# A change to a kernel

A Trainium2 kernel in raw Bass. Each change is traced through the code before it is run; then its result is given, and at the end why.

## The inputs

From the reference program:

~~~python
D_MODEL = 1024
BATCH = 1
SEQ = 512
DEPTH = 1
CHUNK = 64
SSD_HEADS = 8
SSD_HEAD_DIM = 64
SSD_WIDTH = SSD_HEADS * SSD_HEAD_DIM
SSD_GROUPS = 2
SSD_STATE = 128
CONV_WIDTH = 4
XBC_WIDTH = SSD_WIDTH + 2 * SSD_GROUPS * SSD_STATE
HGRN_HEADS = 4
HGRN_HEAD_DIM = 128
HGRN_WIDTH = HGRN_HEADS * HGRN_HEAD_DIM
HGRN_BLOCK = 32
MIX_WIDTH = SSD_WIDTH + HGRN_WIDTH
IN_WIDTH = SSD_WIDTH + XBC_WIDTH + SSD_HEADS + 4 * HGRN_WIDTH
N_EXPERT_GROUPS = 4
EXPERTS_PER_GROUP = 4
N_EXPERTS = N_EXPERT_GROUPS * EXPERTS_PER_GROUP
TOP_K = 2
EXPERT_DIM = 256
EPS = 1e-6
kernel_name = "hymba_ssd_hgrn2_hmoe_trunk"
_drawn_inputs = setup_inputs
def setup_inputs(seed: int = 0) -> dict:
    key = jax.random.key(seed)
    ks = jax.random.split(key, 24)
    f32 = jnp.float32
    nrm = lambda k, shp, sc: jax.random.normal(k, shp, f32) * sc
    dt0 = jnp.exp(jax.random.uniform(ks[5], (DEPTH, SSD_HEADS), f32, math.log(1e-3), math.log(1e-1)))
    return {
        "x": nrm(ks[0], (BATCH, SEQ, D_MODEL), 1.0),
        "norm_mix_w": 1.0 + nrm(ks[1], (DEPTH, D_MODEL), 0.02),
        "w_in": nrm(ks[2], (DEPTH, D_MODEL, IN_WIDTH), D_MODEL ** -0.5),
        "conv_w": nrm(ks[3], (DEPTH, CONV_WIDTH, XBC_WIDTH), CONV_WIDTH ** -0.5),
        "conv_b": nrm(ks[4], (DEPTH, XBC_WIDTH), 0.02),
        "dt_bias": dt0 + jnp.log(-jnp.expm1(-dt0)),
        "a_log": jnp.log(jax.random.uniform(ks[6], (DEPTH, SSD_HEADS), f32, 1.0, 16.0)),
        "d_skip": 1.0 + nrm(ks[7], (DEPTH, SSD_HEADS), 0.1),
        "ssd_norm_w": 1.0 + nrm(ks[8], (DEPTH, SSD_WIDTH), 0.02),
        "hgrn_lb_logits": nrm(ks[9], (DEPTH, HGRN_WIDTH), 0.1),
        "hgrn_norm_w": 1.0 + nrm(ks[10], (DEPTH, HGRN_WIDTH), 0.02),
        "w_out": nrm(ks[11], (DEPTH, MIX_WIDTH, D_MODEL), MIX_WIDTH ** -0.5),
        "norm_ffn_w": 1.0 + nrm(ks[12], (DEPTH, D_MODEL), 0.02),
        "router_group": nrm(ks[13], (DEPTH, D_MODEL, N_EXPERT_GROUPS), D_MODEL ** -0.5),
        "router_expert": nrm(ks[14], (DEPTH, D_MODEL, N_EXPERTS), D_MODEL ** -0.5),
        "w_gate": nrm(ks[15], (DEPTH, N_EXPERTS, D_MODEL, EXPERT_DIM), D_MODEL ** -0.5),
        "w_up": nrm(ks[16], (DEPTH, N_EXPERTS, D_MODEL, EXPERT_DIM), D_MODEL ** -0.5),
        "w_down": nrm(ks[17], (DEPTH, N_EXPERTS, EXPERT_DIM, D_MODEL), EXPERT_DIM ** -0.5),
        "final_norm_w": 1.0 + nrm(ks[18], (D_MODEL,), 0.02),
    }
def setup_inputs(seed=0):
    import zlib
    import numpy as np
    out = dict(_drawn_inputs(seed))
    spreads = {}
    factors = {'ssd_norm_w': 3.103, 'hgrn_norm_w': 3.097, 'norm_ffn_w': 2.897, 'final_norm_w': 2.906}
    for name, (base, spread) in spreads.items():
        noise = np.random.default_rng([zlib.crc32(name.encode()), seed]).standard_normal(out[name].shape)
        drawn = base * np.exp(spread * noise) if base else spread * noise
        out[name] = __import__('jax').numpy.asarray(drawn.astype(out[name].dtype))
    for name, factor in factors.items():
        out[name] = (out[name] * factor).astype(out[name].dtype)
    return out
~~~

## The kernel

This version passes the check below. Parts that the changes do not touch are left out, as marked.

~~~python
from contextlib import ExitStack
import concourse.bass as bass
from concourse import mybir
ALU = mybir.AluOpType
ACT = mybir.ActivationFunctionType
AX_X = mybir.AxisListType.X
F32 = mybir.dt.float32
F32R = mybir.dt.float32r
BF16 = mybir.dt.bfloat16
F16 = mybir.dt.float16
I32 = mybir.dt.int32
U32 = mybir.dt.uint32
P = 128
UNIT = 2048
EPS = 1e-6
BLK = 32
# ... lines 17 to 21 left out
        self.eng, self.sem, self.n = eng, sem, 0
# ... lines 23 to 26 left out
    def link(self, ins):
        self.mark(ins)
        self.eng.wait_ge(self.sem, self.n)
    def sync(self, n=None):
        self.eng.wait_ge(self.sem, self.n if n is None else n)
def trunk(nc, x, norm_mix_w, w_units, w_dt, conv_w, conv_b, dt_bias, a_log, d_skip, ssd_norm_w, hgrn_lb_logits,
          hgrn_norm_w, norm_ffn_w, router_group, router_expert, w_gate_up, w_down, final_norm_w, out):
    _, T, D = x.shape
    TT = T // P
    KD = D // P
    CONV = conv_w.shape[1]
    SH = dt_bias.shape[1]
    SW = ssd_norm_w.shape[1]
# ... lines 40 to 43 left out
    GS = 2
    HPG = SH // GS
    GW = SW // GS
    MT = (SW + HW) // P
    G = router_group.shape[2]
    NE = w_gate_up.shape[0]
    EG = NE // G
    FE = w_gate_up.shape[3] // KD
    assert T == 512 and D == 1024 and XBC == SW + 2 * GS * P and HPG * P == 512 and FE == 256
    UC = UNIT // KD
# ... lines 54 to 58 left out
    units = [(kind, first[kind] + n * UC) for kind, n in
             (("f", 0), ("f", 1), ("x", 0), ("x", 1), ("q", 0), ("x", 2), ("q", 1), ("i", 0), ("i", 1), ("z", 0),
              ("x", 3), ("z", 1), ("g", 0), ("g", 1))]
    n_in = len(units)
    units += [("o", j * UC) for j in range(D // UC)]
    n_front = len(units)
    groups = []
    unit_end = []
    for kind, _ in units:
        groups += [(kind, {"f": "act", "i": "act", "x": "conv"}.get(kind, "dve"))] * 2
        unit_end.append(len(groups))
    def evacuated(g):
        who = groups[g][1]
        return who, sum(w == who for _, w in groups[:g + 1])
    n_in_groups = unit_end[n_in - 1]
    unit_no = {}
    for n, (kind, _) in enumerate(units):
# ... lines 76 to 78 left out
    order = [("dt", 0), ("unit", U["f"][0]), ("dt_tokens", 0), ("unit", U["f"][1]), ("cum", 0),
# ... lines 80 to 89 left out
             ("unit", (U["g"][1], (1,))), ("ssd_out", 3), ("hg_norm", 0), ("gate", 3)]
    order = [(what, (n, (0, 1)) if what == "unit" and isinstance(n, int) else n) for what, n in order]
    CONSTS = 6
    RAW = 3
# ... lines 94 to 99 stand in the diff
            return ctx.enter_context(nc.sbuf_tensor(name, shape, dt))
        def sem(name):
            return ctx.enter_context(nc.semaphore(name))
        raw = sb("raw", [P, RAW, UNIT])
        wh = sb("wh", [P, SPL, UNIT], F32R)
        wl = sb("wl", [P, SPL, UNIT], F32R)
# ... lines 106 to 113 stand in the diff
        upto = sb("upto", [P, P])
        negm = sb("negm", [P, P], BF16)
        blockm = sb("blockm", [P, P])
        rows = sb("rows", [P, P])
# ... lines 118 to 125 left out
        st = sb("st", [P, 6, 24])
        dec = sb("dec", [P, 2, HH])
        hidh = sb("hidh", [P, FE], F32R)
        hidl = sb("hidl", [P, FE], F32R)
        eps = sb("eps", [P, 2])
# ... lines 131 to 136 stand in the diff
            ofs[0] += n
            return arena[:, a:a + n]
# ... lines 139 to 143 left out
        xs = part(TT * SW).rearrange("p (t n) -> p t n", t=TT)
        bct = part(4 * T).rearrange("p (j n) -> p j n", j=4)
        btok = part(TT * GS * P).rearrange("p (t n) -> p t n", t=TT)
# ... lines 147 to 153 stand in the diff
        sct = part(2 * W).rearrange("p (b n) -> p b n", b=2)
# ... lines 155 to 162 stand in the diff
        xw = arena[:, conv0 + 1536:conv0 + 2048]
        sg = q
        sz = X[:, :, 0:SW]
        xres = arena[:, TT * D:2 * TT * D].rearrange("p (t n) -> p t n", t=TT)
        ofs[0] = 0
        raw_a = [raw[:, 0, :], raw[:, 1, :]]
        raw_b = [raw[:, 2, :], part(UNIT)]
        raw_c = [part(UNIT)]
        ofs[0] = 2 * TT * D
        raw_c += [part(UNIT)]
# ... lines 173 to 182 stand in the diff
        iota1 = part(P)
        iotai = part(P).bitcast(I32)
# ... lines 185 to 191 stand in the diff
        slot = part(2 * TT).rearrange("p (c t) -> p c t", c=2)
        mb = part(TT * NE // 2).bitcast(BF16).rearrange("p (t n) -> p t n", t=TT)
        before = part(P // 2).bitcast(BF16)
        onesb = part(P // 2).bitcast(BF16)
        gix = part(NE).bitcast(I32)
        six = part(NE).bitcast(I32)
# ... lines 198 to 204 stand in the diff
        bank = [ctx.enter_context(nc.psum_tensor(f"bank{i}", [P, 512], F32)) for i in range(8)]
        x_in = [sem(f"x_in{i}") for i in range(TT)]
# ... lines 207 to 212 left out
        pool_step = sem("pool_step")
# ... lines 214 to 216 left out
        std_ok = sem("std_ok")
# ... lines 218 to 226 left out
        grp = sem("grp")
        ev_act = sem("ev_act")
        ev_dve = sem("ev_dve")
# ... lines 230 to 266 left out
        yz_ok = sem("yz_ok")
# ... lines 268 to 275 stand in the diff
        bc2_in = sem("bc2_in")
        bc3_in = sem("bc3_in")
        h2_st = sem("h2_st")
# ... lines 279 to 287 stand in the diff
        e2_ok = sem("e2_ok")
# ... lines 289 to 294 left out
        g_tr = sem("g_tr")
# ... lines 296 to 298 left out
        whb_ok = sem("whb_ok")
        whc_ok = sem("whc_ok")
        wla_ok = sem("wla_ok")
        wlb_ok = sem("wlb_ok")
# ... lines 303 to 305 left out
        sil_ok = sem("sil_ok")
        hid_ok = sem("hid_ok")
# ... lines 308 to 318 left out
        ra_in, rb_in, rc_in = ([sem(f"{n}{b}") for b in range(WSETS)] for n in ("ra_in", "rb_in", "rc_in"))
# ... lines 320 to 326 stand in the diff
        MOST = (T + CAP - 1) // CAP
        IN_SET = [(NE - w + WSETS - 1) // WSETS for w in range(WSETS)]
        PER_Y = NE // YB
# ... lines 330 to 338 left out
        def y_free(eng, r, e, first_round):
            if e >= YB or not first_round:
                eng.wait_ge(sca_out[e % YB], (r * PER_Y + e // YB) * 16)
        def front_src(u):
            kind, c = units[u]
            return w_units[((co if kind == "o" else 0) + c) // UC]
        def split_by(eng, u):
            if u < SPL:
                eng.wait_ge(wlp_ok, u + 1)
            else:
                eng.wait_ge(wl_ok, u - SPL + 1)
        block = ctx.enter_context(nc.Block())
        @block.sync
        def _(sp):
# ... lines 353 to 386 left out
            def load_b(e):
                sp.dma_start(raw_b[e % WSETS], w_gate_up[e, 1]).then_inc(rb_in[e % WSETS], 16)
            def load_c(e):
                sp.dma_start(raw_c[e % WSETS], w_down[e]).then_inc(rc_in[e % WSETS], 16)
            def sp_round(r, base, first_round=False):
                for e in range(WSETS if first_round else 0, NE + 1):
                    held = base + e - WSETS + 1 if e >= WSETS else base
                    if e < NE:
                        sp.wait_ge(wla_ok, held * 2)
                        load_a(e)
                    if e - 1 >= (WSETS if first_round else 0):
                        before_c = base + e - WSETS if e > WSETS else base
                        sp.wait_ge(wlc_ok, before_c * 2)
                        load_c(e - 1)
                    if e < NE:
                        sp.wait_ge(wlb_ok, held * 2)
# ... lines 403 to 411 left out
            split_by(sp, n_in + 3)
            load_b(0)
# ... lines 414 to 420 stand in the diff
                sp.wait_ge(sca_out[j], n * (16 * PER_Y))
            for tt in range(TT):
                for c in range(2):
                    sp.dma_start(pairs[tt][:, c, :], pairs_dram[c * T + tt * P:c * T + (tt + 1) * P, :])\
                        .then_inc(pair_in[tt][c], 16)
            for tt in range(TT):
                sp.wait_ge(fin_ok, tt + 1)
                sp.dma_start(out[0, tt * P:(tt + 1) * P, :], xres[:, tt, :]).then_inc(out_st, 16)
            sp.wait_ge(out_st, 16 * TT)
        @block.gpsimd
        def _(pool):
            ch = Chain(pool, pool_step)
            gp = nc.gpsimd
            gp.memset(eps[:, 0:1], EPS)
            gp.memset(eps[:, 1:2], 4 * EPS).then_inc(eps_ok, 1)
# ... lines 436 to 442 left out
            for m in (ident, identb):
                gp.affine_select(out=m[:, :], in_=m[:, :], compare_op=ALU.not_equal, fill=1.0, base=0,
                                 pattern=[[-1, P]], channel_multiplier=1)
            gp.affine_select(out=upto[:, :], in_=upto[:, :], compare_op=ALU.is_ge, fill=0.0, base=0,
                             pattern=[[1, P]], channel_multiplier=-1)
            gp.affine_select(out=negm[:, :], in_=negm[:, :], compare_op=ALU.is_ge, fill=NEG, base=0,
                             pattern=[[1, P]], channel_multiplier=-1)
            ch.link(gp.affine_select(out=blockm[:, :], in_=blockm[:, :], compare_op=ALU.is_ge, fill=0.0, base=0,
                                     pattern=[[1, P]], channel_multiplier=-1))
            bm = blockm[:, :].rearrange("p (n c) -> p n c", c=BLK)
            gp.affine_select(out=bm, in_=bm, compare_op=ALU.is_ge, fill=0.0, base=0,
                             pattern=[[-BLK, P // BLK], [0, BLK]], channel_multiplier=1)
            gp.memset(reset[:, 0, :].rearrange("p (n c) -> p n c", c=BLK)[:, :, 0:1], 0.0)
            gp.memset(sct[:, :, :], 0.0)
            gp.memset(reset[:, 1, :].rearrange("p (n c) -> p n c", c=P)[:, :, 0:1], 0.0).then_inc(const_ok, 1)
            pool.wait_ge(dtw_h, 1)
            gp.tensor_tensor(dtwl[:, :], dtw[:, :], dtwh[:, :].bitcast(F32), ALU.subtract).then_inc(dtw_l, 1)
            for u in range(SPL):
                pool.wait_ge(wh_ok, u + 1)
                gp.tensor_tensor(wl[:, u % SPL, :], raw[:, u % RAW, :], wh[:, u % SPL, :].bitcast(F32),
                                 ALU.subtract).then_inc(wlp_ok, 1)
            for n in range(2):
                pool.wait_ge(mixw_in, 32)
                pool.wait_ge(ev_dve, evacuated(unit_end[U["g"][n]] - 1)[1])
                c = slice(n * UC, (n + 1) * UC)
                gp.tensor_tensor(sg[:, :, c], sg[:, :, c],
                                 bc[:, SW + n * UC:SW + (n + 1) * UC].unsqueeze(1).broadcast_to([P, TT, UC]),
                                 ALU.mult).then_inc(gw_ok, 1)
# ... lines 471 to 479 stand in the diff
            gp.tensor_copy(tokc, iotai[:, 0:2 * TT].rearrange("p (t i) -> p t i", i=2))
            gp.affine_select(out=before, in_=before, compare_op=ALU.is_ge, fill=0.0, base=-1, pattern=[[1, P]],
                             channel_multiplier=-1).then_inc(moe_mem, 1)
# ... lines 483 to 493 stand in the diff
                                      bounds_check=T - 1, oob_is_err=False).then_inc(gat_in[j], 16)
            def split_a(step, e):
                b = e % WSETS
                for h in range(2):
                    c = slice(h * UNIT // 2, (h + 1) * UNIT // 2)
                    pool.wait_ge(wha_ok, step * 2 + (h + 1))
                    gp.tensor_tensor(wl[:, 0, c], raw_a[b][:, c], wh[:, 0, c].bitcast(F32),
                                     ALU.subtract).then_inc(wla_ok, 1)
# ... lines 502 to 511 left out
            def pool_round(r, base, first_round=False):
# ... lines 513 to 519 left out
                for e in range(NE):
                    if e + 2 < NE:
                        split_a(base + e + 2, e + 2)
                    if e + HGB < NE:
# ... lines 524 to 535 stand in the diff
            return cvx[:, jj % 2, :] if jj < 4 else bct[:, jj - 4, :]
        def h4(ap):
            return ap.rearrange("p (m s c) -> p m s c", s=2, c=BLK)
        @block.scalar
        def _(act):
# ... lines 541 to 543 left out
            def round_unit(u):
                act.wait_ge(raw_in[u % RAW], 16 * (u // RAW + 1))
                if u >= SPL:
                    act.wait_ge(grp, unit_end[u - SPL])
                sc.activation(wh[:, u % SPL, :], raw[:, u % RAW, :], ACT.Copy).then_inc(wh_ok, 1)
            def root(dst, sums, scale, e=0):
                return sc.activation(dst, sums, ACT.Sqrt, scale=scale, bias=eps[:, e:e + 1])
            def round_turned(done, tt):
                for i in (2 * tt, 2 * tt + 1):
                    act.wait_ge(tr_ok, done + i + 1)
                    half = i % 2
                    dst = acth[:, :].rearrange("p (k t) -> p k t", k=KD)[:, 4 * half:4 * half + 4, tt * P:(tt + 1) * P]
                    sc.activation(dst, bank[i][:, :].rearrange("p (k t) -> p k t", k=4), ACT.Copy).then_inc(ah_ok, 1)
            act.wait_ge(eps_ok, 1)
            root(hidh[:, 0:1], eps[:, 0:1], 1.0)
            for tt in range(TT):
                act.wait_ge(x_in[tt], 16)
                ch.link(sc.activation(arena[:, tt * D:(tt + 1) * D], X[:, tt, :], ACT.Square,
                                      accum_out=st[:, 0, tt:tt + 1]))
# ... lines 563 to 573 left out
            for what, n in order:
                if what == "unit":
                    n, parts = n
                    kind, c = units[n]
                    for j in parts:
# ... lines 579 to 596 left out
                        elif kind in "gz":
# ... lines 598 to 603 left out
                            sc.activation(gate[:, k % 2, :], bank[g % 2][:, :], ACT.Tanh,
                                          scale=0.5).then_inc(gt_th, 1)
# ... lines 606 to 608 left out
                elif what == "decay":
                    act.wait_ge(hc_ok, 2)
                    act.wait_ge(ev_act, 4)
                    for hd in range(HH):
                        last = sc.activation(lf[:, :, hd * P:(hd + 1) * P], kk[:, :, hd * P:(hd + 1) * P], ACT.Ln,
                                             scale=lb[:, 1, hd:hd + 1], bias=lb[:, 0, hd:hd + 1])
# ... lines 615 to 654 left out
                elif what == "hg_out":
# ... lines 656 to 659 left out
                    sc.activation(sq, bank[5][:, :], ACT.Square).then_inc(hg_sq, 1)
                elif what == "conv_t":
# ... lines 662 to 665 left out
                    sc.activation(dst, src, ACT.Copy).then_inc(cv_ev, 1)
# ... lines 667 to 669 left out
                elif what == "gate":
# ... lines 671 to 673 left out
                    for gr in range(GS):
                        last = sc.activation(gsq[:, (n * GS + gr) * GW:(n * GS + gr + 1) * GW],
                                             X[:, n, gr * GW:(gr + 1) * GW], ACT.Square,
                                             accum_out=st[:, 3, 16 + n * GS + gr:17 + n * GS + gr])
                    ch.link(last)
                elif what == "hg_norm":
                    act.wait_ge(hg_ev, TT)
                    root(st[:, 5, 0:16], st[:, 3, 0:16], 4.0 / P, 1).then_inc(std_ok, 1)
# ... lines 682 to 709 stand in the diff
                act.wait_ge(ra_in[e % WSETS], set_uses(r, e) * 16)
                for c in halves((0, 1)):
                    sc.activation(wh[:, 0, c], raw_a[e % WSETS][:, c], ACT.Copy).then_inc(wha_ok, 1)
            def round_b(r, e, which=(0, 1)):
                act.wait_ge(rb_in[e % WSETS], set_uses(r, e) * 16)
                for c in halves(which):
                    sc.activation(wh[:, 1, c], raw_b[e % WSETS][:, c], ACT.Copy).then_inc(whb_ok, 1)
            def round_c(r, base, e):
                act.wait_ge(dn, (base + e) * 2 + 2)
# ... lines 719 to 725 stand in the diff
            sc.activation(r4[:, 1], r4[:, 0], ACT.Exp).then_inc(ge_ok, 1)
            act.wait_ge(e2_in, 1)
            sc.activation(r1[:, 4], r1[:, 3], ACT.Exp).then_inc(e2_ok, 1)
            ch.link(sc.activation(dec[:, 0, 0:1], ident[:, 0:1], ACT.Silu))
            def round_tokens(step, b):
                for h in range(2):
                    act.wait_ge(g_tr, step * 2 + (h + 1))
                    sc.activation(gth[b][:, h * 512:(h + 1) * 512], bank[2 + h][:, :], ACT.Copy).then_inc(gh_ok, 1)
            def act_expert(r, base, e, first_round):
                step, b = base + e, e % 2
                if e + 1 < NE:
                    round_tokens(step + 1, 1 - b)
# ... lines 738 to 744 stand in the diff
                sc.activation(hidh[:, :], bank[4][:, 0:FE], ACT.Copy).then_inc(hh_ok, 1)
# ... lines 746 to 752 left out
                sc.activation(ysb[e % YB][:, 0:512], bank[5][:, :], ACT.Copy).then_inc(y0_ok, 1)
# ... lines 754 to 772 left out
        def _(dve):
            ve = nc.vector
            ch = Chain(dve, dve_step)
            def rest_turned(done, tt):
                for i in (2 * tt, 2 * tt + 1):
                    dve.wait_ge(ah_ok, done + i + 1)
                    half = i % 2
# ... lines 780 to 807 left out
            for what, n in order:
                if what == "unit":
                    n, parts = n
                    kind, c = units[n]
# ... lines 812 to 983 left out
                elif what == "ssd_out":
# ... lines 985 to 1005 left out
                    ve.tensor_tensor(sz[:, i, :], sz[:, i, :], yt, ALU.mult).then_inc(yz_ok, 1)
                    if i + 1 < TT:
# ... lines 1008 to 1012 left out
                        ve.tensor_tensor(hs, hs, bank[7][:, :], ALU.add).then_inc(hs_ok, 1)
                elif what == "hg_norm":
                    dve.wait_ge(std_ok, TT + 1)
# ... lines 1016 to 1018 left out
            dve.wait_ge(std_ok, TT + 2)
            ch.link(ve.reciprocal(st[:, 1, 16:24], st[:, 5, 16:24]))
            for tt in range(TT):
                if tt:
                    hg_normed(tt)
                for gr in range(GS):
                    c = slice(gr * GW, (gr + 1) * GW)
                    ins = ve.scalar_tensor_tensor(X[:, tt, c], X[:, tt, c],
                                                  st[:, 1, 16 + tt * GS + gr:17 + tt * GS + gr],
                                                  bc[:, c], ALU.mult, ALU.mult)
                ins.then_inc(yg_ok, 1)
# ... lines 1030 to 1052 stand in the diff
                c = slice(units[u][1], units[u][1] + UC)
                if u > n_in and u + SPL - 1 < n_front:
# ... lines 1055 to 1075 stand in the diff
                ch.link(ve.tensor_tensor(w, eq, prio.unsqueeze(1).broadcast_to([P, TT, 4]), ALU.mult))
                ch.link(ve.tensor_reduce(wm, w, AX_X, ALU.max))
                ch.link(ve.tensor_tensor(hot, w, wm.unsqueeze(2).broadcast_to([P, TT, 4]), ALU.is_equal))
            lgg = lg[:, :, 0:G]
# ... lines 1080 to 1082 left out
            ve.tensor_tensor(r4[:, 0], lgg, r1[:, 0].unsqueeze(2).broadcast_to([P, TT, G]),
                             ALU.subtract).then_inc(ge_in, 1)
# ... lines 1085 to 1090 left out
            ve.tensor_tensor(r1[:, 3], r1[:, 2], r1[:, 1], ALU.subtract).then_inc(e2_in, 1)
# ... lines 1092 to 1125 left out
            def rest_tokens(step, b):
                for h in range(2):
                    c = slice(h * 512, (h + 1) * 512)
                    dve.wait_ge(gh_ok, step * 2 + (h + 1))
                    ve.tensor_tensor(gtl[b][:, c], bank[2 + h][:, :], gth[b][:, c].bitcast(F32),
                                     ALU.subtract).then_inc(gl_ok, 1)
            def split_b(step, e):
                b = e % WSETS
                for h in range(2):
                    c = slice(h * UNIT // 2, (h + 1) * UNIT // 2)
                    dve.wait_ge(whb_ok, step * 2 + (h + 1))
                    ve.tensor_tensor(wl[:, 1, c], raw_b[b][:, c], wh[:, 1, c].bitcast(F32),
                                     ALU.subtract).then_inc(wlb_ok, 1)
            def split_c(step, e, h):
                c = slice(h * UNIT // 2, (h + 1) * UNIT // 2)
                dve.wait_ge(whc_ok, step * 2 + (h + 1))
                ve.tensor_tensor(wcl[:, c], raw_c[e % WSETS][:, c], wch[:, c].bitcast(F32),
                                 ALU.subtract).then_inc(wlc_ok, 1)
            def dve_expert(r, base, e, first_round):
                step, b = base + e, e % 2
                if e + 1 < NE:
                    rest_tokens(step + 1, 1 - b)
# ... lines 1148 to 1154 stand in the diff
                ve.tensor_tensor(hidl[:, :], bank[4][:, 0:FE], hidh[:, :].bitcast(F32), ALU.subtract).then_inc(hl_ok, 1)
                if e + 1 < NE:
                    split_b(step + 1, e + 1)
                dve.wait_ge(dn, step * 2 + 4)
                y_free(dve, r, e, first_round)
                ve.tensor_copy(ysb[e % YB][:, 512:1024], bank[6][:, :]).then_inc(y1_ok, 1)
            def dve_round(r, base, first_round=False):
                if not first_round:
                    for j in range(YB):
                        dve.wait_ge(sca_out[j], r * (16 * PER_Y))
                    ve.tensor_scalar(iota1, iota1, float(CAP), None, ALU.add).then_inc(next_ok, 1)
# ... lines 1166 to 1175 stand in the diff
            for freed, n in AHEAD_DVE:
# ... lines 1177 to 1206 left out
        def _(pe):
            te = nc.tensor
# ... lines 1209 to 1234 left out
            def unit(u, g, parts=(0, 1)):
                kind, _ = units[u]
                if u == n_in:
                    turn_mixed(0)
                split_by(pe, u)
                uh = wh[:, u % SPL, :].rearrange("p (k n) -> p k n", k=KD)
                ul = wl[:, u % SPL, :].rearrange("p (k n) -> p k n", k=KD)
                for j in parts:
                    if g >= 2:
                        who, cnt = evacuated(g - 2)
                        pe.wait_ge({"act": ev_act, "dve": ev_dve, "conv": cv_acc}[who], cnt)
                    if kind in "fqx":
                        c = slice(j * P, (j + 1) * P)
                        terms = []
                        for k in range(KD):
                            terms += [(uh[:, k, c], ak[:, k, :]), (uh[:, k, c], al[:, k, :]),
                                      (ul[:, k, c], ak[:, k, :])]
                        ins = products(bank[g % 2][:, :], terms)
                    else:
                        for h in range(2):
                            tt = 2 * j + h
                            t = slice(tt * P, (tt + 1) * P)
                            if u == n_in:
                                if tt + 1 < TT:
                                    turn_mixed(tt + 1)
                                pe.wait_ge(al_ok, 2 * TT + 2 * tt + 2)
                            terms = []
                            for k in range(KD):
                                terms += [(ak[:, k, t], uh[:, k, :]), (ak[:, k, t], ul[:, k, :]),
                                          (al[:, k, t], uh[:, k, :])]
                            ins = products(bank[g % 2][:, h * UC:(h + 1) * UC], terms)
                    ins.then_inc(grp, 1)
                    g += 1
                return g
# ... lines 1269 to 1273 left out
            for what, n in order:
# ... lines 1275 to 1372 left out
                elif what == "ssd_out":
# ... lines 1374 to 1384 left out
                    for gr in range(GS if i else 0):
                        t = slice(i * P, (i + 1) * P)
                        ins = te.matmul(bank[6][:, gr * GW:(gr + 1) * GW], bct[:, GS + gr, t],
                                        hs[:, gr * GW:(gr + 1) * GW], start=True, stop=True)
                    ins.then_inc(ss_y, 1)
                    for gr in range(GS if i + 1 < TT else 0):
                        ins = te.matmul(bank[7][:, gr * GW:(gr + 1) * GW], btok[:, i, gr * P:(gr + 1) * P],
# ... lines 1392 to 1431 stand in the diff
            for tt in range(TT + 1):
# ... lines 1433 to 1447 left out
            def turn_tokens(r, base, e):
                step, j = base + e, e % HGB
                pe.wait_ge(gat_in[j], (r * (NE // HGB) + e // HGB + 1) * 16)
                pe.wait_ge(gl_ok, step * 2 + 2)
                for half in range(2):
# ... lines 1453 to 1455 left out
                    ins.then_inc(g_tr, 1)
# ... lines 1457 to 1519 left out
def kernel(**inputs):
# ... lines 1521 to 1533 left out
    ne, _, fe2 = both.shape
# ... lines 1535 to 1548 left out
~~~

## The check

Each version is built for the chip and then run in the instruction-level simulator with its race detector on. The run must end, and the outputs must be finite and agree with the reference within bounds. A version can fail by a data race, a semaphore race, a deadlock, NaN or inf, wrong values, a read of memory that it has not written, or a refusal by the build. The simulator fills memory that was never written with NaN and refuses most reads of bytes that still belong to an earlier tile.

## Change 1, to the kernel above

~~~diff
--- before.py
+++ after.py
@@ -94,6 +94,8 @@
     SPL = 2
     WSETS = 3
     HGB = 4
+    HROW = D + 4
+    NL = G + NE
     YB = 4
     with ExitStack() as ctx:
         def sb(name, shape, dt=F32):
@@ -106,8 +108,9 @@
         acth = sb("acth", [P, KD * T], F32R)
         actl = sb("actl", [P, KD * T], F32R)
         bc = sb("bc", [P, D])
-        X = sb("X", [P, TT, D])
-        arena = sb("arena", [P, 23552])
+        Xf = sb("X", [P, HGB * HROW])
+        X = Xf[:, 0:TT * D].rearrange("p (t n) -> p t n", t=TT)
+        arena = sb("arena", [P, 22528])
         ident = sb("ident", [P, P])
         identb = sb("identb", [P, P], BF16)
         ones = sb("ones", [P, P])
@@ -131,6 +134,8 @@
         gate = sb("gate", [P, 2, 2 * UC])
         rt = sb("rt", [P, KD, G + NE])
         reset = sb("reset", [P, 2, T], BF16)
+        rth = sb("rth", [P, KD, 2 * NL], F32R)
+        turn2 = sb("turn2", [P, 2, UC], F32R)
         ofs = [0]
         def part(n):
             a = ofs[0]
@@ -147,7 +152,6 @@
         conv0 = ofs[0]
         cvx = part(2 * T).rearrange("p (b n) -> p b n", b=2)
         acc = part(2 * T).rearrange("p (b n) -> p b n", b=2)
-        yt = part(T)
         hg0 = ofs[0]
         b32, b128, ep, en, x32, x64, ke = (part(W) for _ in range(7))
         qb = part(2 * W).rearrange("p (b n) -> p b n", b=2)
@@ -155,8 +159,8 @@
         ket = part(W)
         S = part(W)
         sq = part(W)
-        hs = part(SW)
-        assert ofs[0] <= 23552
+        hs, yt = S, x32
+        assert ofs[0] <= 22528
         gsq = arena[:, hg0:hg0 + 4 * W]
         E = arena[:, conv0:conv0 + SH * P]
         xdt = arena[:, conv0 + 1024:conv0 + 1536]
@@ -173,10 +177,11 @@
         raw_a += [part(UNIT)]
         raw_b += [part(UNIT)]
         raw_c += [part(UNIT)]
-        hg = [X[:, j, :] for j in range(HGB)]
-        h2t = part(2 * D).rearrange("p (b n) -> p b n", b=2)
-        ysb = [h2t[:, 0, :], h2t[:, 1, :], part(D), part(D)]
-        onehot = part(2 * TT * P // 2).bitcast(F16).rearrange("p (c t s) -> p c t s", c=2, t=TT)
+        hg = [Xf[:, j * HROW:(j + 1) * HROW] for j in range(HGB)]
+        ysb = [part(D) for _ in range(YB)]
+        turnh = [hidh[:, :], turn2[:, 0, :]]
+        turnl = [hidl[:, :], turn2[:, 1, :]]
+        onehot = gate[:, 0, :].bitcast(F16).rearrange("p (c t s) -> p c t s", c=2, t=TT)
         vals = part(2 * TT * NE).bitcast(F16).rearrange("p (c t i e) -> p c t i e", c=2, t=TT, i=2)
         sil = part(FE)
         hid = part(FE)
@@ -185,7 +190,11 @@
         tokc = part(2 * TT).rearrange("p (t i) -> p t i", i=2)
         prio = part(EG)
         lg = part(TT * (G + NE)).rearrange("p (t n) -> p t n", t=TT)
-        lgf = h2t[0:G + NE, 0, 0:T]
+        lgf = ysb[0][0:2 * NL, 0:T]
+        sqs = arena[:, ofs[0] - YB * D:ofs[0]]
+        sel = part(NL)
+        rs = part(4 * TT).rearrange("p (t n) -> p t n", n=4)
+        ss = part(TT * D // UC).rearrange("p (t u) -> p t u", t=TT)
         r4 = part(12 * TT * 4).rearrange("p (i t n) -> p i t n", i=12, t=TT)
         r1 = part(12 * TT).rearrange("p (i t) -> p i t", i=12)
         r16 = part(6 * TT * NE).rearrange("p (i t n) -> p i t n", i=6, t=TT)
@@ -198,7 +207,7 @@
         rnd = part(4)
         rounds = part(1).bitcast(I32)
         pairs = [arena[:, a:a + 2 * D].rearrange("p (c n) -> p c n", c=2) for a in (0, 2 * D, 8 * D, 10 * D)]
-        assert ofs[0] <= 23552
+        assert ofs[0] <= 22528
         wch, wcl = acth[:, 0:UNIT], actl[:, 0:UNIT]
         gth = [acth[:, UNIT + b * D:UNIT + (b + 1) * D] for b in range(2)]
         gtl = [actl[:, UNIT + b * D:UNIT + (b + 1) * D] for b in range(2)]
@@ -268,8 +277,6 @@
         yg_ok = sem("yg_ok")
         mixw_in = sem("mixw_in")
         gw_ok = sem("gw_ok")
-        h2_evb = sem("h2_evb")
-        lg_t = sem("lg_t")
         eps_ok = sem("eps_ok")
         lb_exp = sem("lb_exp")
         lg_c = sem("lg_c")
@@ -279,9 +286,16 @@
         rt_in = sem("rt_in")
         moe_mem = sem("moe_mem")
         h2_ok = sem("h2_ok")
-        h2_tr = sem("h2_tr")
-        h2_ev = sem("h2_ev")
         lg_mm = sem("lg_mm")
+        sq_ok = sem("sq_ok")
+        rs_ok = sem("rs_ok")
+        rth_ok = sem("rth_ok")
+        rtl_ok = sem("rtl_ok")
+        tk_ok = sem("tk_ok")
+        tkh_ok = sem("tkh_ok")
+        tkl_ok = sem("tkl_ok")
+        rk_ok = sem("rk_ok")
+        zero_ok = sem("zero_ok")
         ge_in = sem("ge_in")
         ge_ok = sem("ge_ok")
         e2_in = sem("e2_in")
@@ -320,7 +334,7 @@
         gat_in = [sem(f"gat_in{j}") for j in range(HGB)]
         sca_out = [sem(f"sca_out{j}") for j in range(YB)]
         pair_in = [[sem(f"pair_in{t}_{c}") for c in range(2)] for t in range(TT)]
-        h2_dram = nc.dram_tensor("h2_dram", (T, D), F32, kind="Internal").ap()
+        h2_dram = nc.dram_tensor("h2_dram", (T, HROW), F32, kind="Internal").ap()
         pairs_dram = nc.dram_tensor("pairs_dram", (2 * T, D), F32, kind="Internal").ap()
         AHEAD_DVE = ((gl_ok, 2), (hl_ok, 1), (hid_ok, 1), (y1_ok, 1))
         CAP = 112
@@ -414,7 +428,7 @@
             load_b(2)
             load_c(2)
             sp_round(0, 0, True)
-            sp.wait_ge(h2_ok, TT)
+            sp.wait_ge(h2_ok, 2 * (n_front - n_in))
             sp.dma_start(bc[:, :], final_norm_w[None, :].broadcast_to([P, D])).then_inc(bc3_in, 16)
             n = later_rounds(sp, sp_round)
             for j in range(YB):
@@ -471,9 +485,14 @@
             pool.wait_ge(yg_ok, TT)
             gp.memset(onesb, 1.0)
             gp.memset(before, 1.0)
+            gp.memset(rs, 0.0)
+            gp.memset(sel, 0.0)
             for i in range(EG):
                 gp.memset(prio[:, i:i + 1], float(EG - i))
             ch.link(gp.iota(iotai, [[1, P]], base=1, channel_multiplier=0))
+            for first_row in (0, NL):
+                ch.link(gp.affine_select(out=sel, in_=sel, compare_op=ALU.not_equal, fill=1.0, base=-first_row,
+                                         pattern=[[-1, NL]], channel_multiplier=1))
             ch.link(gp.tensor_copy(iota1, iotai))
             ch.link(gp.iota(iotai[:, 0:2 * TT].rearrange("p (t i) -> p t i", i=2), [[P, TT], [T, 2]], base=-NO_SLOT,
                             channel_multiplier=1))
@@ -483,11 +502,11 @@
             def gather(base, e, first_round):
                 j = e % HGB
                 if e >= HGB:
-                    pool.wait_ge(g_tr, (base + e - HGB + 1) * 2)
+                    pool.wait_ge(hid_ok, base + e - HGB + 2)
                 elif first_round:
                     pool.wait_ge(tab_ok, 1)
                 else:
-                    pool.wait_ge(g_tr, base * 2)
+                    pool.wait_ge(hid_ok, base + 1)
                 pool.sem_inc(pool_tick, 1)
                 gp.indirect_dma_start(hg[j][0:CAP, :], None, h2_dram,
                                       bass.IndirectOffsetOnAxis(ap=gix[0:CAP, e:e + 1], axis=0),
@@ -524,12 +543,9 @@
                         gather(base, e + HGB, first_round)
                     scatter(r, base, e)
             split_a(0, 0)
-            for h in range(2):
-                c = slice(h * UNIT // 2, (h + 1) * UNIT // 2)
-                pool.wait_ge(whb_ok, h + 1)
-                gp.tensor_tensor(wl[:, 1, c], raw_b[0][:, c], wh[:, 1, c].bitcast(F32),
-                                 ALU.subtract).then_inc(wlb_ok, 1)
-            pool.wait_ge(h2_st, 16 * TT)
+            pool.wait_ge(h2_st, 16 * (n_front - n_in + 1))
+            gp.memset(Xf[:, :].rearrange("p (j n) -> p j n", j=HGB)[:, :, D:D + 1], 0.0).then_inc(zero_ok, 1)
+            pool.wait_ge(zero_ok, 1)
             pool_round(0, 0, True)
             later_rounds(pool, pool_round)
         def conv_at(jj):
@@ -682,28 +698,24 @@
             root(st[:, 5, 16:24], st[:, 3, 16:24], 1.0 / GW, 1).then_inc(std_ok, 1)
             for tt in range(TT):
                 round_turned(2 * TT, tt)
-            for u in range(n_in, n_front):
-                if u + SPL < n_front:
-                    round_unit(u + SPL)
-            def turned_half(tt):
-                act.wait_ge(h2_tr, 2 * tt + 2)
-                act.wait_ge(lg_t, tt - 1)
-                sc.activation(h2t[:, tt % 2, 512:1024], bank[3 + 2 * (tt % 2)][:, :], ACT.Copy).then_inc(h2_evb, 1)
-            def store_normed(tt):
-                act.wait_ge(h2_ok, tt + 1)
-                act.dma_start(h2_dram[tt * P:(tt + 1) * P, :], X[:, tt, :]).then_inc(h2_st, 16)
-            for t in range(0, TT, 2):
-                act.wait_ge(ev_dve, evacuated(len(groups) - 2 + t // 2)[1])
+            def squares(u, t):
+                act.wait_ge(ev_dve, evacuated(2 * u + t // 2)[1])
+                c = slice(units[u][1], units[u][1] + UC)
                 for tt in (t, t + 1):
-                    last = sc.activation(X[:, tt, :], xres[:, tt, :], ACT.Square, accum_out=st[:, 0, tt:tt + 1])
-                ch.link(last)
-                root(st[:, 5, t:t + 2], st[:, 0, t:t + 2], 1.0 / D).then_inc(std_ok, 1)
-            store_normed(0)
-            store_normed(1)
-            store_normed(TT - 2)
-            store_normed(TT - 1)
-            turned_half(2)
-            turned_half(3)
+                    n = (u - n_in) * TT + tt
+                    last = sc.activation(sqs[:, n * UC:(n + 1) * UC], xres[:, tt, c], ACT.Square,
+                                         accum_out=ss[:, tt, u - n_in:u - n_in + 1])
+                return last
+            def turned_high(u, tp):
+                for n in (4 * (u - n_in) + 2 * tp, 4 * (u - n_in) + 2 * tp + 1):
+                    act.wait_ge(tk_ok, n + 1)
+                    if n >= 2:
+                        act.wait_ge(rk_ok, n - 1)
+                    sc.activation(turnh[n % 2], bank[2 + n % 4][:, 0:UC], ACT.Copy).then_inc(tkh_ok, 1)
+            def store_rows(u):
+                act.wait_ge(h2_ok, 2 * (u - n_in) + 2)
+                c = slice(units[u][1], units[u][1] + UC)
+                act.dma_start(h2_dram[:, c].rearrange("(t p) n -> p t n", p=P), X[:, :, c]).then_inc(h2_st, 16)
             def halves(which):
                 return [slice(h * UNIT // 2, (h + 1) * UNIT // 2) for h in which]
             def round_a(r, e):
@@ -719,7 +731,30 @@
                 act.wait_ge(rc_in[e % WSETS], set_uses(r, e) * 16)
                 for c in halves((0, 1)):
                     sc.activation(wch[:, c], raw_c[e % WSETS][:, c], ACT.Copy).then_inc(whc_ok, 1)
-            round_a(0, 0)
+            act.wait_ge(rt_in, 32)
+            sc.activation(rth[:, :, 0:NL], rt[:, :, :], ACT.Copy).then_inc(rth_ok, 1)
+            for u in range(n_in, n_front):
+                squares(u, 0)
+                if u > n_in:
+                    turned_high(u - 1, 1)
+                turned_high(u, 0)
+                last = squares(u, 2)
+                if u == n_front - 1:
+                    last.then_inc(sq_ok, 1)
+                else:
+                    store_rows(u)
+                if u + SPL < n_front:
+                    round_unit(u + SPL)
+                elif u + 1 < n_front:
+                    act.wait_ge(grp, unit_end[u])
+                    round_a(0, 0)
+            turned_high(n_front - 1, 1)
+            store_rows(n_front - 1)
+            act.wait_ge(rs_ok, 1)
+            root(st[:, 5, 0:TT], st[:, 0, 0:TT], 1.0 / D).then_inc(std_ok, 1)
+            act.wait_ge(rs_ok, 2)
+            act.dma_start(h2_dram[:, D:HROW].rearrange("(t p) n -> p t n", p=P), rs).then_inc(h2_st, 16)
+            act.wait_ge(grp, unit_end[n_front - 1])
             round_b(0, 0)
             round_c(0, 0, 0)
             act.wait_ge(ge_in, 1)
@@ -738,7 +773,8 @@
                 if e:
                     round_c(r, base, e)
                 act.wait_ge(gu_b, step + 1)
-                sc.activation(sil, bank[b][:, 0:FE], ACT.Silu).then_inc(sil_ok, 1)
+                sc.activation(sil, bank[b][:, 0:FE], ACT.Silu,
+                              scale=hg[e % HGB][:, D:D + 1]).then_inc(sil_ok, 1)
                 if e + 1 < NE:
                     round_b(r, e + 1, (0,))
                 act.wait_ge(hid_tr, step + 1)
@@ -1030,23 +1066,11 @@
                 if tt:
                     rest_turned(2 * TT, tt - 1)
             rest_turned(2 * TT, TT - 1)
-            def turned(tt):
-                dve.wait_ge(h2_tr, 2 * tt + 1)
-                if tt >= 2:
-                    dve.wait_ge(lg_t, tt - 1)
-                ins = ve.tensor_copy(h2t[:, tt % 2, 0:512], bank[2 + 2 * (tt % 2)][:, :])
-                if tt < 2:
-                    dve.wait_ge(h2_tr, 2 * tt + 2)
-                    ins = ve.tensor_copy(h2t[:, tt % 2, 512:1024], bank[3 + 2 * (tt % 2)][:, :])
-                ins.then_inc(h2_ev, 1)
-            def ffn_norm(t):
-                dve.wait_ge(std_ok, TT + 3 + t // 2)
-                ch.link(ve.reciprocal(st[:, 1, t:t + 2], st[:, 5, t:t + 2]))
-                if t == 0:
-                    dve.wait_ge(bc2_in, 16)
-                for tt in (t, t + 1):
-                    ve.scalar_tensor_tensor(X[:, tt, :], xres[:, tt, :], st[:, 1, tt:tt + 1], bc[:, :], ALU.mult,
-                                            ALU.mult).then_inc(h2_ok, 1)
+            def turned_low(u, tp):
+                for n in (4 * (u - n_in) + 2 * tp, 4 * (u - n_in) + 2 * tp + 1):
+                    dve.wait_ge(tkh_ok, n + 1)
+                    ve.tensor_tensor(turnl[n % 2], bank[2 + n % 4][:, 0:UC], turnh[n % 2].bitcast(F32),
+                                     ALU.subtract).then_inc(tkl_ok, 1)
             split_unit(owed)
             dve.wait_ge(xres_in, 16)
             for u in range(n_in, n_front):
@@ -1055,21 +1079,35 @@
                     split_unit(u + SPL - 1)
                 for t in range(0, TT, 2):
                     dve.wait_ge(grp, g + 1)
-                    ve.tensor_tensor(xres[:, t:t + 2, c], bank[g % 2][:, :].rearrange("p (t n) -> p t n", t=2),
-                                     xres[:, t:t + 2, c], ALU.add).then_inc(ev_dve, 1)
+                    ins = ve.tensor_tensor(xres[:, t:t + 2, c], bank[g % 2][:, :].rearrange("p (t n) -> p t n", t=2),
+                                           xres[:, t:t + 2, c], ALU.add).then_inc(ev_dve, 1)
                     g += 1
-                    if u == n_front - 1:
-                        if t:
-                            turned(0)
-                            turned(1)
-                        ffn_norm(t)
-            turned(2)
-            turned(3)
-            dve.wait_ge(lg_t, TT)
-            ve.tensor_copy(lgf, bank[7][0:G + NE, :]).then_inc(lg_c, 1)
+                    dve.wait_ge(ev_dve, evacuated(g - 1)[1])
+                    if u == n_in and t == 0:
+                        dve.wait_ge(bc2_in, 16)
+                    ve.tensor_tensor(X[:, t:t + 2, c], xres[:, t:t + 2, c],
+                                     bc[:, c].unsqueeze(1).broadcast_to([P, 2, UC]), ALU.mult).then_inc(h2_ok, 1)
+                    if u == n_in and t:
+                        dve.wait_ge(rth_ok, 1)
+                        ve.tensor_tensor(rth[:, :, NL:2 * NL], rt[:, :, :], rth[:, :, 0:NL].bitcast(F32),
+                                         ALU.subtract).then_inc(rtl_ok, 1)
+                    if t:
+                        turned_low(u, 0)
+                    elif u > n_in:
+                        turned_low(u - 1, 1)
+            dve.wait_ge(sq_ok, 1)
+            ve.tensor_reduce(st[:, 0, 0:TT], ss, AX_X, ALU.add).then_inc(rs_ok, 1)
+            turned_low(n_front - 1, 1)
+            dve.wait_ge(std_ok, TT + 3)
+            dve.wait_ge(moe_mem, 1)
+            ve.reciprocal(rs[:, :, 0], st[:, 5, 0:TT]).then_inc(rs_ok, 1)
+            for tp in range(2):
+                dve.wait_ge(rk_ok, 4 * (n_front - n_in) - 2 + 2 * tp)
+                ve.tensor_copy(lgf[:, tp * UC:(tp + 1) * UC], bank[6 + tp][0:2 * NL, 0:UC]).then_inc(lg_c, 1)
             dve.wait_ge(lg_mm, 1)
-            dve.wait_ge(moe_mem, 1)
-            ch.link(ve.tensor_copy(lg, bank[6][:, 0:TT * (G + NE)].rearrange("p (t n) -> p t n", t=TT)))
+            dve.wait_ge(rs_ok, 2)
+            ch.link(ve.tensor_tensor(lg, bank[2][:, 0:TT * NL].rearrange("p (t n) -> p t n", t=TT),
+                                     rs[:, :, 0:1].broadcast_to([P, TT, NL]), ALU.mult))
             def first_max(scores, top, hot, eq, w, wm):
                 ch.link(ve.tensor_reduce(top, scores, AX_X, ALU.max))
                 ch.link(ve.tensor_tensor(eq, scores, top.unsqueeze(2).broadcast_to([P, TT, 4]), ALU.is_equal))
@@ -1148,7 +1186,8 @@
                 if e:
                     split_c(step, e, 0)
                 dve.wait_ge(sil_ok, step + 1)
-                ve.tensor_tensor(hid, bank[b][:, FE:2 * FE], sil, ALU.mult).then_inc(hid_ok, 1)
+                ve.scalar_tensor_tensor(hid, bank[b][:, FE:2 * FE], hg[e % HGB][:, D:D + 1], sil, ALU.mult,
+                                        ALU.mult).then_inc(hid_ok, 1)
                 if e:
                     split_c(step, e, 1)
                 dve.wait_ge(hh_ok, step + 1)
@@ -1166,10 +1205,9 @@
                     dve.wait_ge(next_ok, r)
                     find_all()
                     tables(r)
+                split_b(base, 0)
                 split_c(base, 0, 0)
                 split_c(base, 0, 1)
-                if not first_round:
-                    split_b(base, 0)
                 rest_tokens(base, 0)
                 for e in range(NE):
                     dve_expert(r, base, e, first_round)
@@ -1392,40 +1430,47 @@
                                         xw[:, gr * GW:(gr + 1) * GW], start=True, stop=True)
                     if i + 1 < TT:
                         ins.then_inc(ss_h, 1)
+            def turn_rows(u, tp):
+                j = u - n_in
+                pe.wait_ge(h2_ok, 2 * j + tp + 1)
+                for n in (4 * j + 2 * tp, 4 * j + 2 * tp + 1):
+                    k = 2 * j + n % 2
+                    if n >= 4:
+                        pe.wait_ge(tkl_ok, n - 3)
+                    for h in range(2):
+                        ins = te.transpose(bank[2 + n % 4][:, h * P:(h + 1) * P],
+                                           X[:, 2 * tp + h, k * P:(k + 1) * P], ident[:, :])
+                    ins.then_inc(tk_ok, 1)
+            def route(u, tp):
+                j = u - n_in
+                for n in (4 * j + 2 * tp, 4 * j + 2 * tp + 1):
+                    k = 2 * j + n % 2
+                    pe.wait_ge(tkh_ok, n + 1)
+                    te.matmul(bank[6 + tp][0:2 * NL, 0:UC], rth[:, k, :], turnh[n % 2], start=(k == 0), stop=False)
+                    pe.wait_ge(tkl_ok, n + 1)
+                    ins = te.matmul(bank[6 + tp][0:2 * NL, 0:UC], rth[:, k, :], turnl[n % 2], start=False,
+                                    stop=(k == KD - 1))
+                    ins.then_inc(rk_ok, 1)
             for u in range(n_in, n_front):
-                g = unit(u, g)
+                if u == n_in:
+                    g = unit(u, g)
+                    pe.wait_ge(rtl_ok, 1)
+                    turn_rows(u, 0)
+                    continue
+                g = unit(u, g, (0,))
+                turn_rows(u - 1, 1)
+                route(u - 1, 0)
+                g = unit(u, g, (1,))
+                turn_rows(u, 0)
+                route(u - 1, 1)
             pe.sem_inc(dn, 2)
-            def turn_normed(tt):
-                pe.wait_ge(h2_ok, tt + 1)
-                if tt >= 2:
-                    pe.wait_ge(h2_ev, tt - 1)
-                for half in range(2):
-                    for k in range(4):
-                        ins = te.transpose(bank[2 + 2 * (tt % 2) + half][:, k * P:(k + 1) * P],
-                                           X[:, tt, (4 * half + k) * P:(4 * half + k + 1) * P], ident[:, :])
-                    ins.then_inc(h2_tr, 1)
-            def route(tt):
-                pe.wait_ge(h2_ev, tt + 1)
-                if tt >= 2:
-                    pe.wait_ge(h2_evb, tt - 1)
-                ht = h2t[:, tt % 2, :].rearrange("p (k t) -> p k t", k=KD)
-                for k in range(KD):
-                    ins = te.matmul(bank[7][0:G + NE, tt * P:(tt + 1) * P], rt[:, k, :], ht[:, k, :],
-                                    start=(k == 0), stop=(k == KD - 1))
-                ins.then_inc(lg_t, 1)
-            turn_normed(0)
-            turn_normed(1)
-            pe.wait_ge(rt_in, 32)
-            route(0)
-            turn_normed(2)
-            route(1)
-            turn_normed(3)
-            route(2)
-            route(3)
-            pe.wait_ge(lg_c, 1)
+            route(n_front - 1, 0)
+            turn_rows(n_front - 1, 1)
+            route(n_front - 1, 1)
+            pe.wait_ge(lg_c, 2)
             for tt in range(TT):
-                ins = te.transpose(bank[6][:, tt * (G + NE):(tt + 1) * (G + NE)], lgf[:, tt * P:(tt + 1) * P],
-                                   ident[0:G + NE, 0:G + NE])
+                ins = te.matmul(bank[2][:, tt * NL:(tt + 1) * NL], lgf[:, tt * P:(tt + 1) * P], sel[0:2 * NL, :],
+                                start=True, stop=True)
             ins.then_inc(lg_mm, 1)
             keep_warm(20)
             pe.wait_ge(m_ok, 1)
~~~

### Trace

**Step 1. The hunks.**
- Constants: `HROW` = 1028, `NL` = 4 + 16 = 20.
- `X` becomes a view of `Xf`, with 4·1028 floats. `arena` shrinks from 23552 to 22528 floats. `rth` and `turn2` are new.
- `hs, yt = S, x32` replaces two parts.
- `hg` rows widen to 1028, `ysb` gets four parts, and `onehot` moves to `gate[:, 0, :]`. New views and parts are `turnh`, `turnl`, `sqs`, `sel`, `rs` and `ss`, and `lgf` moves to `ysb[0]`.
- Semaphores: `h2_evb`, `lg_t`, `h2_tr` and `h2_ev` go. `sq_ok`, `rs_ok`, `rth_ok`, `rtl_ok`, `tk_ok`, `tkh_ok`, `tkl_ok`, `rk_ok` and `zero_ok` come.
- SP: the wait becomes `h2_ok` ≥ 8.
- Pool: it sets `rs` and `sel`, gathers wait on `hid_ok`, its first split of b goes, and it zeroes column D of `Xf`.
- ACT: squares per column slice into `sqs`, high halves of turned rows, row stores, and a scaled Silu.
- DVE: unnormalised rows into `X`, low halves, sums and reciprocal, and logits scaled by `rs`.
- PE: `turn_rows` and `route` are woven into the out units, with banks 2–5 for turning, 6–7 for logits and 2 for turning back.

**Step 2. Space.** In floats, `X` adds 16, `rth` adds 8·40 = 320, `turn2` adds 512 and `arena` gives back 1024. The net is −176 floats, or −704 bytes. For the second arena layout, `ofs[0] = 2 * TT * D` = 8192. The parts `raw_c[1]`, `raw_a[2]`, `raw_b[2]` and `raw_c[2]` end at 16384.

| part | floats |
|---|---|
| ysb | 16384–20480 |
| vals | 20480–20608 |
| sil | 20608–20864 |
| hid | 20864–21120 |
| iota1 | 21120–21248 |
| iotai | 21248–21376 |
| tokc | 21376–21384 |
| prio | 21384–21388 |
| lg | 21388–21468 |

Then `sel` 20, `rs` 16, `ss` 16, `r4` 192, `r1` 48, `r16` 384, `slot` 8, `mb` 32, `before` 64, `onesb` 64, `gix` 16, `six` 16, `rnd` 4 and `rounds` 1 end at 22349. That is below 22528. The front layout's sum has lines left out.

**Step 3. What does `sqs` cover?** `sqs = arena[:, ofs[0] - YB * D:ofs[0]]` is evaluated right after `lg`, so it is 21468 − 4096 = 17372 up to 21468. It ends at the end of `lg`, not at the end of `ysb`. It therefore covers most of `ysb`, then `vals`, `sil`, `hid`, `iota1`, `iotai`, `tokc`, `prio` and `lg`. `lgf` lies in 16384–16896 and stays outside. Are any covered bytes live when the squares are written?

**Step 4. Who writes them, and when?** ACT writes `sqs[:, n * UC:(n + 1) * UC]` with `n = (u - n_in) * TT + tt`, over 16 trips.
- n = 0 writes 17372–17628, in `ysb`, which is not yet used.
- n = 8 writes 19420–19676, also in `ysb`.
- n = 14 writes 20956–21212, reaching the first 92 floats of `iota1`.
- n = 15 writes 21212–21468: the rest of `iota1`, and all of `iotai`, `tokc`, `prio` and `lg`.

Pool writes `prio` by `gp.memset(prio[:, i:i + 1], float(EG - i))`, `iota1` by `gp.tensor_copy(iota1, iotai)`, and `tokc` by a copy. All stand after `pool.wait_ge(yg_ok, TT)`, and `moe_mem` follows.

**Step 5. Does a wait order the two writers?** The last squares wait for `ev_dve`, which DVE raises after `grp` from PE. Earlier ACT waits in the new tail are on `ev_dve`, `tk_ok`, `rk_ok`, `h2_ok`, `rt_in`, `grp` and the raw loads. In the new tail, DVE reaches `dve.wait_ge(moe_mem, 1)` only after `sq_ok`, which the last square itself raises. In the out units PE waits on `h2_ok`, `tkh_ok`, `tkl_ok` and `rtl_ok`, and in `unit` on `wl_ok`, `ev_dve`, `al_ok` and `yg_ok`, none of them raised by Pool. Pool's `gw_ok` and `wlp_ok` come before its memsets. The Pool block from `yg_ok` through `moe_mem` is printed and signals nobody else. In the other direction, Pool waits on nothing from these squares before its writes. The two writes to `prio`, `iota1` and `tokc` are therefore unordered. The Trainium skill's overview says engines run in parallel and synchronise only through semaphores.

**Step 6. Are the bytes used afterwards?** `first_max` multiplies by `prio.unsqueeze(1)`, and `dve_round` adds `CAP` to `iota1`. On the likely schedule Pool finishes early, and ACT then leaves squares of the residual where 4, 3, 2, 1 and 1…128 belong. Wrong numbers would follow the race. `lg` itself is rewritten after `sq_ok`, so that overlap is harmless.

**Step 7. Can the new rings stall before that point?** For the first out unit, PE turns n = 0, 1 after `h2_ok` ≥ 1, ACT copies each after `tk_ok`, and DVE takes the rest after `tkh_ok`. For the next unit, `turn_rows(u - 1, 1)` turns n = 2, 3, and `route(u - 1, 0)` brings `rk_ok` to 2. ACT's n = 2 needs `rk_ok` ≥ 1 and n = 3 needs 2, both met. n = 4 needs `tkl_ok` ≥ 1 on PE and `rk_ok` ≥ 3 on ACT, which `route(u - 1, 1)` gives. At the end n = 14 needs `rk_ok` ≥ 13, and DVE reads bank 6 at 14 and bank 7 at 16, the total. No cycle shows.

**Step 8. Stores and the zeroed column.** Four row stores and one `rs` store make `h2_st` 80 = 16·5, matching Pool's wait. Before the last store ACT has passed `tk_ok` 16, so PE has finished reading `X` when Pool zeroes through `Xf`. `rs` is filled by Pool before `moe_mem`, which DVE awaits before the reciprocal, and `rs_ok` 2 precedes the store. This part is ordered.

**Step 9. Operands and aliases.** `sel` has ones at p = j and p = j + 20, so the 40-row product adds the two halves. The moving and stationary sides are both fp32. The Silu scale and the DVE scalar are [P, 1] columns, which ScalarE and VectorE allow. `onehot` takes 1024 halves in 512 floats of `gate`, an exact fit. For `hs, yt = S, x32`, most lines using `S` and `x32` are left out, so that alias stays undecided.

**Step 10. Weighing.** The `sqs` overlap with `iota1`, `tokc` and `prio` follows from printed offsets and holds on every schedule: two engines write the same bytes with no ordering semaphore. The detector should meet this before the corrupted tables reach the output comparison. Wrong values are the second consequence. The forecast is a data race.

Verdict before the run: it fails with a data race (chance of passing: 5 in 100).

### Result

The version failed with a data race.

~~~text
RaceCondition: Single-core race (core 0)
WRITE(arena) without proper synchronization with prior op WRITE(arena) which is Pool instruction #40, but this WRITE is only synchronized with Pool instructions through #28.
Prior Instruction I-453 :  PL TensorCopy wait:S[pool_step]>=5 out=[dt.float32@arena_set+21120:[[22528, 128], [1, 128]]] in=[dt.int32@arena_set+21248:[[22528, 128], [1, 128]]]  update:S[pool_step]++1
Current Instruction I-1477 : ACT Activation wait:S[ev_dve]>=20 out=[dt.float32@arena_set+20956:[[22528, 128], [1, 256]], dt.float32@arena_set+21515:[[22528, 128], [1, 1]]] in=[dt.float32@arena_set+6912:[[22528, 128], [1, 256]], 0, 1, 0] func=ActivationFunctionType.Square 
~~~

## Trying a fix

Steps 3 to 5 found this. The earlier write is Pool's `iota1` copy at 21120; the current one is ACT's square n = 14, starting at 20956. Pool synchronization reaches only #28, not #40. `sqs` must occupy `ysb` alone, which also clears `iotai`, `tokc`, `prio` and `lg`.

~~~diff
--- before.py
+++ after.py
@@ -180,4 +180,5 @@
         hg = [Xf[:, j * HROW:(j + 1) * HROW] for j in range(HGB)]
         ysb = [part(D) for _ in range(YB)]
+        sqs = arena[:, ofs[0] - YB * D:ofs[0]]
         turnh = [hidh[:, :], turn2[:, 0, :]]
         turnl = [hidl[:, :], turn2[:, 1, :]]
@@ -192,5 +193,4 @@
         lg = part(TT * (G + NE)).rearrange("p (t n) -> p t n", t=TT)
         lgf = ysb[0][0:2 * NL, 0:T]
-        sqs = arena[:, ofs[0] - YB * D:ofs[0]]
         sel = part(NL)
         rs = part(4 * TT).rearrange("p (t n) -> p t n", n=4)
~~~

`sqs` becomes 16384–20480, exactly sixteen slices of 256, with no space added. It now overlaps `lgf`, but DVE writes that only after `sq_ok`, raised by the last square. Two risks remain: the `S`/`x32` alias, and `Xf` columns 4096–4107, which the `X` view never writes and `hg[3]` spans, so unfilled token slots could carry NaN. Whether that reaches an output likely depends on left-out lines. A pass is more likely than not. Chance of passing: 70 in 100.

The patched version produced NaN or inf.

~~~text
NonfiniteError: bank3 has 564 nan elements, 0.860595703125%
~~~

### A second try, on top of the first

The first fault is gone; a second that it hid now shows. The message names only bank3 and 564 NaN elements. `HROW` spaces gather buffers at 1028, so `hg[3]` spans 3084–4112 of `Xf`, while `X` fills only 0–4096. Its feature columns 1012–1023, at 4096–4107, stay unwritten in slots the gather skips; Pool zeroes only column 4108 there. The likely token turn, read by `bank[2 + h]` users, puts features 512–1023 into bank3. These 12 columns become 12 partitions there, and 564 = 12·47 fits 47 unfilled rows. The change's wider rows set this off. A repair can write those 12 columns before the first gather. Zeroing them beside the column-D memset reuses `zero_ok`; buffers 0 to 2 lie inside `X`, apart from padding.

~~~diff
--- before.py
+++ after.py
@@ -545,4 +545,5 @@
             split_a(0, 0)
             pool.wait_ge(h2_st, 16 * (n_front - n_in + 1))
+            gp.memset(Xf[:, TT * D:(HGB - 1) * HROW + D], 0.0)
             gp.memset(Xf[:, :].rearrange("p (j n) -> p j n", j=HGB)[:, :, D:D + 1], 0.0).then_inc(zero_ok, 1)
             pool.wait_ge(zero_ok, 1)
~~~

The memset fills 4096–4107, next to but not over the zeroed column 4108, and nothing else writes there before the gathers. Pool waits for `zero_ok`, raised by the following memset, before issuing any gather, and `gat_in` carries that order to PE. Counts and space stay the same. Skipped slots then hold finite features with a zero scale. The run had already reached token turning, so the remaining risk is a later race or wrong values in the expert rounds. Chance of passing: 86 in 100.

The patched version passed the check.

The pass confirms that the patch cures the second fault; the first try had already ended the race. It was not run on a chip. The added memset is the only difference between the last two runs, so its effect is shown; the path through `turn_tokens`, guessed from left-out lines, agrees with that. The patch gives nothing up. "apart from padding" is false: buffers 0 to 2 end at 3084, padding included, inside `X`. "with a zero scale" holds only at a buffer's first use: column D is zeroed once, so later a skipped slot that an earlier gather filled keeps that row and its scale.

## Why change 1 failed

Two writes by different engines to the same bytes need an order between them. The Trainium skill's big-picture page says engines synchronise only through semaphores and calls unsynchronised access a real hazard. Before the change no `sqs` existed: the squares went into `X[:, tt, :]`, away from Pool's tables. A chip would be harmed too: when the square lands last, `iota1` holds squares, and later code uses `iota1` (not run).

The second rule concerns buffers that a gather fills only in part: every byte that is read later needs an earlier write. The gather names only `hg[j][0:CAP, :]`, and slots it skips keep what was there. Before the change `hg[j]` was `X[:, j, :]`, so old rows of `X` filled every buffer completely. The NaN is the simulator's fill. Whether the results of skipped slots could reach an output on a chip depends on left-out lines of the scatter.

The trace in hindsight. The forecast was right. Steps 3, 4 and 5 decided it: the extent of `sqs`, the slices that reach Pool's tables, and the missing order. The first run settles that no left-out wait orders the pair. Step 8 checked the order of the accesses to `Xf` but not whether all of it is written, and this is where the second fault lay hidden: the race stopped the run before the expert rounds. Counting `Xf` as 4·1028 against the 4096 floats of the `X` view would have shown it. Step 7's rings and the `hs, yt = S, x32` alias that step 9 left open are both kept by the patched version, which passed. The wrong values that step 6 forecast were not reported; they would come from the same overlap, which the patched version lacks.

To carry over. When a scratch view is cut backwards from a running allocation offset, compute its start and end at the very line where it stands, and list each part it covers together with the engines that read or write it and the order between those accesses and its own. When a view grows past the one that used to fill it, list who writes the extra bytes before they are read.
